# A change to a kernel

A Trainium2 kernel in raw Bass. Each change is traced through the code before it is run; then its result is given, and at the end why.

## The inputs

From the reference program:

~~~python
D_MODEL = 1024
BATCH = 1
SEQ = 256
DEPTH = 4
GRID_W = 64
CTX_LEN = 256
N_MIXERS = 3
EPS = 1e-6
NEG_INF = -1e30
ROPE_BASE = 10000.0
ADA_STD = 0.02
A_HEADS = 16
A_KV_HEADS = 4
A_HEAD_DIM = 64
A_WINDOW = 128
A_BLOCK = 128
A_WIDTH = A_HEADS * A_HEAD_DIM
A_KV_WIDTH = A_KV_HEADS * A_HEAD_DIM
A_IN = 2 * A_WIDTH + 2 * A_KV_WIDTH
B_HEADS = 8
B_NOPE = 128
B_ROPE = 64
B_VDIM = 128
B_Q_RANK = 256
B_KV_RANK = 128
B_BLOCK = 128
B_WIDTH = B_HEADS * B_VDIM
B_IN = B_Q_RANK + B_KV_RANK + B_ROPE + B_WIDTH
C_HEADS = 4
C_QK_DIM = 128
C_V_DIM = 256
C_QK_WIDTH = C_HEADS * C_QK_DIM
C_WIDTH = C_HEADS * C_V_DIM
C_CONV = 5
C_CHUNK = 128
C_IN = 2 * C_QK_WIDTH + 3 * C_WIDTH + 4 * C_HEADS
F_BIAS = 3.0
DEPTH_2 = 1
HEAD_DIM = 64
NSA_HEADS = 8
NSA_KV_GROUPS = 2
SWA_HEADS = 8
SWA_KV_GROUPS = 2
FOX_HEADS = 8
MIX_WIDTH = 8 * HEAD_DIM
N_BRANCH = 3
Q_BLOCK = 128
CMP_LEN = 32
CMP_STRIDE = 16
CMP_HIDDEN = 256
SLC_LEN = 64
SLC_TOPK = 8
NSA_WINDOW = 256
SWA_WINDOW = 128
def setup_inputs(seed=0):
    out = dict(first_inputs(seed))
    for name, value in second_inputs(seed + 1).items():
        if name != "x":
            out[name + "_2"] = value
    return out
def setup_inputs(seed=0):
    import zlib
    import numpy as np
    out = dict(_drawn_inputs(seed))
    spreads = {}
    factors = {'l0_sink': 8.0,
     'l1_g_qa': 3.462,
     'l3_sink': 8.0,
     'norm_mix_2': 3.319,
     'qk_gain_2': 5.247,
     'cmp_pos_2': 4.487,
     'sinks_2': 22.164,
     'conv_b_2': 6.197,
     'norm_ffn_2': 4.503}
    for name, (base, spread) in spreads.items():
        noise = np.random.default_rng([zlib.crc32(name.encode()), seed]).standard_normal(out[name].shape)
        drawn = base * np.exp(spread * noise) if base else spread * noise
        out[name] = jnp.asarray(drawn.astype(out[name].dtype))
    for name, factor in factors.items():
        out[name] = (out[name] * factor).astype(out[name].dtype)
    return out
~~~

## The kernel

This version passes the check below. Parts that the changes do not touch are left out, as marked.

~~~python
from contextlib import ExitStack
import numpy as np
import concourse.bass as bass
from concourse import mybir
F32 = mybir.dt.float32
ALU = mybir.AluOpType
ACT = mybir.ActivationFunctionType
AX_X = mybir.AxisListType.X
P = 128
D = 1024
DC = D // P
SEQ = 256
LT = SEQ // P
TILES = 2 * LT
HALF = 512
STRIP = 32
# ... lines 17 to 27 left out
A_HEADS, A_DIM = 16, 64
B_HEADS, B_NOPE, B_ROPE, B_V = 8, 128, 64, 128
B_QR, B_KVR = 256, 128
C_HEADS, C_QK, C_V, C_TAPS = 4, 128, 256, 5
# ... lines 32 to 36 left out
DOWN_PAIRS = [list(range(2 * _i, min(2 * _i + 2, FFC // 2))) for _i in range(DOWN_BLOCKS)]
# ... lines 38 to 45 left out
EARLY = 4
# ... lines 47 to 52 left out
LOWEST = -3.0e38
KINDS = ("window", "latent", "mlstm", "window")
# ... lines 55 to 62 stand in the diff
                     31: (0, 6, 8), 33: (1, 6, 8)},
                 1: {12: (0, 0, 2), 13: (0, 2, 4), 14: (1, 0, 2), 15: (1, 2, 4), 16: (0, 4, 8), 17: (1, 4, 6), 18: (1, 6, 8)},
                 2: {16: (0, 0, 2), 17: (0, 2, 3), 18: (0, 3, 4)},
                 3: {14: (0, 0, 3), 15: (0, 3, 6), 16: (1, 0, 3), 17: (1, 3, 6), 18: (0, 6, 8)}}
def weight_blocks():
    blocks = []
    blocks += [(f"0 {n}", BLOCK) for n in ("ada 2", "kv", "ada 3", "ada 0", "ada 1")]
    for layer, kind in enumerate(KINDS):
        if kind == "window":
            names = ("q0", "ada 4", "q1", "ada 5", "z0") if layer == 0 else ("q0", "q1", "kv", "z0")
            blocks += [(f"{layer} {n}", BLOCK) for n in names]
            blocks += [(f"{layer + (what == 'ada')} {what}{'' if what == 'z' else ' '}{i}", BLOCK) for what, i in BESIDE_BLOCKS[layer]]
# ... lines 75 to 94 left out
BLOCKS = weight_blocks()
BLOCK_AT = {name: i for i, (name, _) in enumerate(BLOCKS)}
# ... lines 97 to 132 left out
def group_stages():
    va = lambda n: ("va" * n)[:n]
    out = []
    for layer, kind in enumerate(KINDS):
        last = layer == len(KINDS) - 1
# ... lines 138 to 159 left out
        else:
            out += [(f"{layer} v", "a")] + last_turn + [(f"{layer} v", "a"), last_gate, (f"{layer} v", "aa")]
            out += [(f"{layer} gate logits", "v"), (f"{layer} gates", "v"), (f"{layer} quads", "vv"), gate, (f"{layer} quads", "vvv"), (f"{layer} cum", "v"), (f"{layer} z", "v"), (f"{layer} gT", "v"),
                    (f"{layer} z", "v" * 7)]
        if kind == "latent":
            out += [(stage, "v") for stage in beside_stages(layer)]
# ... lines 166 to 171 stand in the diff
            out += [(f"{layer} y1", "v")]
            if t:
# ... lines 174 to 178 left out
    owners = {"cum": "v", "hid": "a", "cumT": "v", "hidT": "a", "cmp begin": "v", "cmpT": "v", "sc": "v", "pT": "va", "m": "a", "br": "v"}
    for name, k, _ in branch_items():
        if name == "cmp" or (name in ("m", "sc") and k[1]):
            continue
        stage = "s branch" if name == "br" else "s cmp" if name == "cmp begin" else f"s {name}"
# ... lines 184 to 190 left out
for _stage, _owners in group_stages():
    STAGES.setdefault(_stage, []).extend(range(len(OWNERS), len(OWNERS) + len(_owners)))
    GROUP_STAGE += [_stage] * len(_owners)
    OWNERS += _owners
BESIDE_STAGES = [_n for _l in BESIDE for _n in beside_stages(_l)] + ["s m"]
# ... lines 196 to 202 stand in the diff
        BANK_OF.append(_last)
        BEFORE.append(None)
        continue
    if _stage.endswith(" late") and _stage != "0 late" or _g == STAGES["2 y0"][0]:
        BANK_OF.append(LATE_BANK)
        BEFORE.append(STAGES["2 y0"][0] if _stage == "3 late" else None)
        continue
# ... lines 210 to 216 stand in the diff
    BEFORE.append(_holder.get(_last))
    _holder[_last] = _g
# ... lines 219 to 223 left out
SLOT_OF = [Z_CHUNKS.index(c) for c in range(DC)]
# ... lines 225 to 239 left out
def build(nc, dram, out):
    with ExitStack() as ctx:
        def sbuf(name, shape):
            return ctx.enter_context(nc.sbuf_tensor(name, shape, F32))
        sems = {}
        def flag(name):
            if name not in sems:
                sems[name] = ctx.enter_context(nc.semaphore(name.replace(" ", "_")))
            return sems[name]
        ring = sbuf("ring", [P, RING, BLOCK])
        arena = sbuf("arena", [P, 8 * 4096])
        consts = sbuf("consts_sb", [P, 6 * P + 2 * SEQ])
        strip_sum = sbuf("strip_sum", [P, STRIP])
        masks = sbuf("masks_sb", [P, 4, HALF])
        vec = sbuf("vec", [P, N_VECTORS])
        gate_rows = sbuf("gate_rows", [P, 2, D])
        gate_turned = sbuf("gate_turned", [DC, 2, P])
        probs = sbuf("probs", [P, ROWS, HALF + 4])
        probs_t = sbuf("probs_t", [P, 2, HALF])
        key_bias = sbuf("key_bias", [P, 4])
        cond = sbuf("cond_sb", [P, DC, 2])
# ... lines 261 to 267 stand in the diff
        rstd = sbuf("rstd", [P, 80])
        power = sbuf("power", [P, 80])
        gates = sbuf("gates_sb", [P, TILES, 16])
        logf = sbuf("logf", [P, TILES, 8])
        gsum = sbuf("gsum", [P, TILES, 8])
        negf = sbuf("negf", [P, TILES, 8])
        table = sbuf("table_sb", [BUCKETS, 16])
        half_gain = sbuf("half_gain", [P, 16])
        region = lambda i, n=1: arena[:, 4096 * i:4096 * (i + n)]
        X, XN, HT, QT, KT, V, Z, R = (region(i) for i in range(8))
        tokens = lambda r, n=TILES: r[:, :n * D].rearrange("p (t d) -> p t d", t=n)
        feats = lambda r, w=HALF: r.rearrange("p (c t) -> p c t", t=w)
        x, xn, o, v, z = tokens(X), tokens(XN), tokens(XN), tokens(V), tokens(Z)
        y = v
        hT, qT, kT = feats(HT), feats(QT), feats(KT)
# ... lines 283 to 285 left out
        rows_of = {0: row_pairs(R), 1: row_pairs(XN), 3: row_pairs(R)}
        turned_of = {0: turned_pairs(KT[:, 2 * HALF:]), 1: turned_pairs(HT), 3: turned_pairs(KT[:, 2 * HALF:])}
        down = V[:, 0:4 * 384].rearrange("p (t n) -> p t n", t=TILES)
        rankT = XN[:, 0:3 * HALF].rearrange("p (c t) -> p c t", c=3)
# ... lines 290 to 295 left out
        token_sums = {layer: [quarter(r[:, 1024 * i:1024 * i + 1024]) for i in range(4)] for layer, r in ((0, Z), (1, QT), (2, R))}
        thirds = lambda r: [quarter(r[:, 1024 * i:1024 * i + 1024]) for i in range(3)]
# ... lines 298 to 303 stand in the diff
        grow = feats(R)
        gT, far_rows, far = probs_t[0:8, 0, :], probs_t[0:8, 1, 64:128].rearrange("p (a t) -> p a t", t=8), probs_t[:, 1, 0:64].rearrange("p (k t) -> p k t", k=8)
        near = XN.rearrange("p (u n) -> p u n", n=P)
        decay_rows = [[probs[:, 0, 0:HALF], probs[:, 1, 0:HALF]], [probs[:, 2, 0:HALF], probs_t[:, 0, :]], [HT[:, 0:HALF], HT[:, HALF:2 * HALF]]]
        decay_turned = HT[:, 2 * HALF:4 * HALF].rearrange("p (s n) -> p s n", s=2)
        oT = feats(R)
        neg_top, floor = logf, gsum
        shift_strip = probs_t[:, 1, 0:DC * STRIP].rearrange("p (k n) -> p k n", k=DC)
        gate_logits, small_logits = probs_t[0:16, 1, :], probs_t[:, 1, 0:SEQ]
        hT2 = HT[:, 0:2048].rearrange("p (c t) -> p c t", c=DC)
# ... lines 314 to 316 left out
        squares = [(X[:, 2048:4096], XN[:, 3200:3584]), (HT[:, 2048:4096], XN[:, 3584:3968])]
# ... lines 318 to 353 left out
        ident, turn, ones, upto, since = (cst(i) for i in range(5))
# ... lines 355 to 368 left out
        made, saved_v, saved_a = flag("made"), flag("saved_by_vector"), flag("saved_by_scalar")
# ... lines 370 to 392 left out
        for layer in (0, 1, 3):
# ... lines 394 to 471 left out
        for layer, kind in enumerate(KINDS):
# ... lines 473 to 491 left out
        for layer in (0, 1, 3):
# ... lines 493 to 504 left out
        def modulation_group(layer, which):
            return STAGES[f"{layer} {which}"][0]
# ... lines 507 to 510 left out
        def ring_block(name):
            i = BLOCK_AT[name]
            return ring[:, SLOT_AT[i], :], weights_in[SLOT_AT[i]], 16 * LOADS_IN_SLOT[i]
# ... lines 514 to 534 left out
        z_before, y_before, total, tanhs_before = {}, {}, 0, 0
        for layer in range(len(KINDS)):
# ... lines 537 to 554 left out
        def small_weights(b):
            return ring_block(f"s {SMALL[b]}")[0].rearrange("p (k n) -> p k n", k=DC)
        tokens_of = lambda t, j: hT2[:, 4 * j:4 * j + 4, rows(t)]
        small_token_sums = [XN[:, HALF * i:HALF * (i + 1)].rearrange("p (k n) -> p k n", n=P) for i in range(4)]
# ... lines 559 to 569 left out
            return [(mergedT[:, 4 * (i % 2):4 * (i % 2) + 4, rows(i // 2)], ps[:, :].rearrange("p (c t) -> p c t", c=4), 0.5, None)]
        def down_block(i):
# ... lines 572 to 578 stand in the diff
            def begin(g):
                assert g == groups_begun[0], (g, groups_begun, GROUP_STAGE[g])
                groups_begun[0] += 1
                return free_bank(g)
# ... lines 583 to 590 left out
            def weights(name):
                block_, arrived, value = ring_block(name)
                pe.wait_ge(arrived, value)
                return block_
            def project(g, pairs, out=None, stop_inc=True):
                ps = begin(g)
# ... lines 597 to 599 left out
                return last.then_inc(made, 1)
            def weights_done(name):
                block_free_at[BLOCK_AT[name]] = (made, groups_begun[0])
            def turn_group(g, sources):
# ... lines 604 to 609 left out
                last.then_inc(made, 1)
# ... lines 611 to 621 left out
            def half_modulation(half):
                g, w = modulation_group(0, f"scale{half}"), ring_block("0 ada 2")[0]
                pe.wait_ge(*((flag("first_half_in"), 16) if half == 0 else ring_block("0 ada 2")[1:]))
# ... lines 625 to 628 left out
            def half_turn(half):
                pe.wait_ge(saved_v, V_UPTO[modulation_group(0, f"scale{half}") + 1])
                ps = begin(modulation_group(0, f"scale{half} turn"))
                for j in range(2):
                    last = mm(ps[:, 2 * j:2 * j + 2], mod_row[:, rows(j)], strip_sum[:, 0:2], start=True, stop=True)
                last.then_inc(made, 1)
            def modulation_products(layer, i):
                which, blocks = modulation_of(layer, i)
                g, slot = modulation_group(layer, which), 2 * (EARLY - 1 - blocks.index(i))
                if i == blocks[0]:
                    free_bank(g)
                if i == blocks[-1]:
                    begin(g)
                w = weights(f"{layer} ada {i}")
                for k in range(DC):
                    strip = slice(STRIP * (k % 4), STRIP * (k % 4 + 1))
                    last = mm(bank[BANK_OF[g]][strip, :], cond_strip[:, k, slot:slot + STRIP], w[:, k * HALF:(k + 1) * HALF],
                              start=(i == blocks[0] and k < 4), stop=(i == blocks[-1] and k >= 4), tile_position=(0, strip.start))
                if i == blocks[-1]:
                    last.then_inc(made, 1)
                    weights_done(f"{layer} ada {i}")
                else:
# ... lines 651 to 656 stand in the diff
                for k in range(DC):
                    strip = slice(STRIP * (k % 4), STRIP * (k % 4 + 1))
                    last = mm(ps[strip, :], cond_strip[:, k, 2 * EARLY - 4:2 * EARLY - 4 + STRIP], w[:, k * HALF:(k + 1) * HALF],
                              start=(k < 4), stop=False, tile_position=(0, strip.start))
                last.then_inc(modulation_made, 1)
                modulations.append((layer, 5))
                block_free_at[BLOCK_AT[f"{layer} ada 5"]] = (modulation_made, len(modulations))
                pe.wait_ge(flag("unit_ready"), 1)
                pe.wait_ge(flag("late_sums_ready"), layer)
# ... lines 666 to 672 stand in the diff
                g, n = modulation_group(layer, turn_name(which)), 2 * len(MODULATION[layer][which])
                pe.wait_ge(saved_v, V_UPTO[modulation_group(layer, which) + 1])
                ps = begin(g)
                for j in range(4):
                    last = mm(ps[:, n * j:n * j + n], mod_row[:, rows(j)], strip_sum[:, 0:n], start=True, stop=True)
                last.then_inc(made, 1)
            def beside_step(layer, i):
# ... lines 680 to 686 left out
                if i in turns:
                    modulation_turn(layer + 1, "early")
                if layer in FIRST_OUTPUTS and i in FIRST_OUTPUTS[layer]:
                    first_outputs(layer, *FIRST_OUTPUTS[layer][i])
            def first_outputs(layer, t, a, b):
# ... lines 692 to 701 left out
                for slot in range(a, b):
                    if layer != 2:
                        done = 2 * t + slot // 4 if layer == 1 else slot // 2 * tiles + t
                        pe.wait_ge(w_saved, first_pair[layer] // 2 + done + 1)
# ... lines 706 to 708 left out
                if b == DC:
                    last.then_inc(made, 1)
            def z_products(layer, tiles, i, chunks):
# ... lines 712 to 719 left out
                if chunks[-1] == DC - 1:
                    last.then_inc(made, 1)
                    if i % 4 == 3:
                        weights_done(f"{layer} z{Z_CHUNKS[i] // 4}")
            def merge_products(j, chunks):
# ... lines 725 to 731 left out
                if chunks[-1] == DC - 1:
                    last.then_inc(made, 1)
                    if j % 2:
                        weights_done(f"s m{j // 2}")
            def strips(g, pairs, n):
                ps = begin(g)
                for k, (a, b) in enumerate(pairs):
                    strip = slice(STRIP * (k % 4), STRIP * (k % 4 + 1))
                    last = mm(ps[strip, 0:n], a, b, start=(k < 4), stop=(k >= len(pairs) - 4), tile_position=(0, strip.start))
                last.then_inc(made, 1)
            def cumulated():
# ... lines 743 to 746 left out
                mm(ps[:, 8:16], upto, logf[:, 1, :], start=False, stop=True).then_inc(made, 1)
            def cumulated_turn():
# ... lines 749 to 753 left out
                last.then_inc(made, 1)
# ... lines 755 to 759 left out
            def hidden_turn(w):
# ... lines 761 to 764 left out
                last.then_inc(made, 1)
            def compressed():
# ... lines 767 to 775 left out
                last.then_inc(made, 1)
                weights_done("s cmp_w2")
            def compressed_scores(part):
# ... lines 779 to 791 left out
                if part == SC_PARTS - 1:
                    last.then_inc(made, 1)
# ... lines 794 to 902 left out
            def attend_window(layer):
# ... lines 904 to 934 left out
                def outputs(k):
# ... lines 936 to 951 left out
                    for e in range(2):
                        value = slice(A_DIM * (q["kv"] + e), A_DIM * (q["kv"] + e + 1))
# ... lines 954 to 1019 left out
            def seven_products(layer, b, at_product=None, between=None):
# ... lines 1021 to 1059 left out
                product(6, part_of(hT, 1, 1), t4).then_inc(made, 1)
                weights_done(f"{layer} {QUADS[layer][b]}")
            def output_projection(layer, tiles):
                groups, src = y_groups(layer), oT if KINDS[layer] == "mlstm" else qT
                chunk = lambda k: SLOT_OF[k] if KINDS[layer] == "window" else k
                for half in range(2):
                    w = weights(f"{layer} out{half}")
                    for t in range(tiles):
# ... lines 1068 to 1075 left out
                        if half == 0 and t < (1 if KINDS[layer] == "mlstm" else 2):
                            done = max(b for g, _, b in FIRST_OUTPUTS[layer].values() if g == t)
                            if done < DC:
                                first_outputs(layer, t, done, DC)
# ... lines 1080 to 1085 stand in the diff
                    if layer < 3 and half:
                        late_modulation(layer + 1)
            def first_turn(c, tiles):
                ps = bank[BANK_OF[STAGES["0 hT"][c]]]
                for t in tiles:
                    last = nc.tensor.transpose(ps[:, rows(t)], xn[:, t, rows(c)], ident)
                return last
            def last_turns(chunks):
                for c in chunks:
                    begin(STAGES["0 hT"][c])
                    first_turn(c, (TILES - 1,)).then_inc(made, 1)
            def key_products(c, chunks):
                g, w = STAGES["0 qkv"][c], ring_block("0 kv")[0]
# ... lines 1099 to 1107 left out
                if chunks[-1] == DC - 1:
                    last.then_inc(made, 1)
# ... lines 1110 to 1113 left out
            def key_bias_turn():
# ... lines 1115 to 1118 left out
                last.then_inc(made, 1)
            def value_products(chunks):
                w = weights("0 kv")
                for k in chunks:
                    pe.wait_ge(flag("shifted_by_scalar") if k % 2 else flag("shifted_by_vector"), k // 2 + 1)
                    for t in range(TILES):
# ... lines 1125 to 1131 left out
                        if k == DC - 1:
                            last.then_inc(made, 1)
# ... lines 1134 to 1172 left out
            for layer, kind in enumerate(KINDS):
# ... lines 1174 to 1233 left out
                else:
# ... lines 1235 to 1257 left out
                    last.then_inc(made, 1)
# ... lines 1259 to 1272 left out
            def small_products(b, which):
# ... lines 1274 to 1276 left out
                for i in which:
# ... lines 1278 to 1299 left out
                    last.then_inc(made if i == 6 else small_made, 1)
# ... lines 1301 to 1320 left out
            last.then_inc(made, 1)
# ... lines 1322 to 1367 left out
            for f, g in enumerate(groups):
                gated_products(f, begin(g), rows(1) if f < 2 else slice(0, SEQ)).then_inc(made, 1)
# ... lines 1370 to 1409 left out
        def _(dve):
            vec_op = nc.vector
            steps = flag("vector_step")
            taken = [0]
            def step(ins):
                taken[0] += 1
                return ins.then_inc(steps, 1)
            def settle():
                dve.wait_ge(steps, taken[0])
            def wait_made(g):
                dve.wait_ge(made, g + 1)
# ... lines 1421 to 1434 left out
            def save_modulation(layer, which):
                ps = wait_made(modulation_group(layer, which))
                half = {"scale0": 0, "scale1": 1}.get(which[:6])
                if half is not None and "turn" in which:
                    at = slice(8 + 2 * half, 10 + 2 * half)
                    vec_op.tensor_tensor(mod[:, at, :], ps[:, 0:4].rearrange("p (j r) -> p j r", r=2),
                                         vcol("0 b_ada")[:, at].unsqueeze(2).broadcast_to([P, 2, 2]), ALU.add).then_inc(saved_v, 1)
                elif "turn" not in which:
                    n = HALF if half is None else SEQ
                    vec_op.tensor_copy(mod_row[:, 0:n], ps[:, 0:n]).then_inc(saved_v, 1)
                else:
                    blocks = MODULATION[layer]["early" if which == "turn" else which[:-5]]
                    at, n = slice(4 * blocks[0], 4 * blocks[-1] + 4), len(blocks)
                    vec_op.tensor_tensor(mod[:, at, :].rearrange("p (i j) r -> p i j r", j=4),
                                         ps[:, 0:8 * n].rearrange("p (j i r) -> p i j r", i=n, r=2),
                                         vcol(f"{layer} b_ada")[:, at].rearrange("p (i j) -> p i j", j=4).unsqueeze(3)
                                         .broadcast_to([P, n, 4, 2]), ALU.add).then_inc(saved_v, 1)
# ... lines 1452 to 1458 left out
            def scale_columns(layer):
                dve.wait_ge(saved_v, V_UPTO[modulation_group(layer, "turn") + 1])
                vec_op.scalar_tensor_tensor(mod[:, 8:16, :], mod[:, 8:16, :], 1.0,
                                            vcol(f"{layer} g_pre").unsqueeze(2).broadcast_to([P, 8, 2]), ALU.add, ALU.mult)\
                    .then_inc(flag("mod_ready"), 1)
                dve.wait_ge(flag("mod_ready"), layer)
            def first_scale(part):
                dve.wait_ge(saved_v, V_UPTO[modulation_group(0, f"scale{part} turn") + 1])
# ... lines 1467 to 1471 left out
            def add_shift():
                dve.wait_ge(saved_v, V_UPTO[modulation_group(0, "shift turn") + 1])
# ... lines 1474 to 1482 left out
            def scale_gates(layer):
                dve.wait_ge(saved_v, V_UPTO[modulation_group(layer, "late turn") + 1])
# ... lines 1485 to 1492 left out
            def normalise(root, t):
                dve.wait_ge(flag("roots_done"), root_at[f"{root} {t}"])
                vec_op.tensor_scalar(xn[:, t, :], x[:, t, :], rstd[:, t:t + 1], None, ALU.mult).then_inc(flag("normed"), 1)
# ... lines 1496 to 1527 left out
            def attend_window(layer):
# ... lines 1529 to 1548 left out
                def save_output(k):
                    q = pairs[2 * k]
                    dve.wait_ge(w_out, k0 + k + 1)
                    if layer == 1:
                        heads = slice(q["h"], q["h"] + 4)
# ... lines 1554 to 1556 left out
                    vec_op.tensor_tensor(
                        qT[:, 2 * q["q"]:2 * q["q"] + 2, rows(q["t"])],
                        o_bank[(k0 + k) % 2][:, 0:2 * P].rearrange("p (c t) -> p c t", c=2),
# ... lines 1560 to 1565 stand in the diff
                        rotate(8 + i, 9 + i)
                    if 1 <= i <= n:
# ... lines 1568 to 1639 left out
            def save_branch(i):
                (m, half, t), g = branch_of[i], STAGES["s branch"][i]
                cols = slice(HALF * half, HALF * (half + 1))
# ... lines 1643 to 1646 left out
                vec_op.scalar_tensor_tensor(dst, merge[m][t][:, cols], 1.0, ps[:, :], ALU.add, ALU.mult).then_inc(saved_v, 1)
# ... lines 1648 to 1715 left out
            def finish_log_forget(rows_of, target, value):
                dve.wait_ge(flag("softplus"), value)
                dve.wait_ge(flag("forget_ready"), value)
# ... lines 1719 to 1731 left out
            def combine(layer, b, between):
                at, g, scale = FIRST_QUAD[layer] + b, STAGES[f"{layer} quads"][b], QUAD_SCALE[layer]
                first, total, other = pair_of(first_part), pair_of(part_sum), pair_of(other_sum)
# ... lines 1735 to 1745 left out
                add(total, 2, first, 0).then_inc(parts_v, 1)
                between("second")
                dve.wait_ge(parts_made, 6 * at + 4)
                add(other, 3, total, 2).then_inc(parts_v, 1)
                between("third")
                dve.wait_ge(parts_made, 6 * at + 5)
                add(total, 4, total, 3).then_inc(parts_v, 1)
                add(target(1, 1), 3, total, 4).then_inc(parts_v, 1)
# ... lines 1754 to 1757 left out
                dve.wait_ge(made, g + 1)
                add(target(1, 0), 6, total, 4).then_inc(saved_v, 1)
                between("last")
            def mlstm(layer):
# ... lines 1762 to 1869 left out
                def products(i):
# ... lines 1871 to 1873 left out
                    for d in range(2):
                        row, cols = decay_rows[i % 3][d], q["used"][d]
# ... lines 1876 to 1878 left out
                def reciprocals(i):
                    q, s = decay[i], 2 * i % SLOTS
                    sums, out = stat[:, 2, s:s + 2], stat[:, 3, s:s + 2]
# ... lines 1882 to 1887 left out
                def both_directions(i):
                    q, s = decay[i], 2 * i % SLOTS
                    d = 1 - q["base"]
                    base, other, cols = decay_rows[i % 3][q["base"]], decay_rows[i % 3][d], q["used"][d]
# ... lines 1892 to 1894 left out
                def save_output(i):
                    q = decay[i]
                    cols = slice(C_V * q["h"], C_V * (q["h"] + 1))
# ... lines 1898 to 1900 left out
                def normalise_head(j):
                    t, h = j // C_HEADS, j % C_HEADS
                    dve.wait_ge(flag("roots_done"), root_at[f"{layer} head {j}"])
                    cols = slice(C_V * h, C_V * (h + 1))
                    vec_op.scalar_tensor_tensor(o[:, t, cols], o[:, t, cols], rstd[:, 16 + 4 * t + h:17 + 4 * t + h],
                                                z[:, t, cols], ALU.mult, ALU.mult).then_inc(flag("heads_normed"), 1)
# ... lines 1907 to 1923 left out
                                     half_gain[:, 0:4].unsqueeze(2).broadcast_to([P, 4, P]), ALU.mult).then_inc(saved_v, 1)
            def halves(region_, tiles):
# ... lines 1926 to 1948 stand in the diff
                    half, t = i // tiles, i % tiles
                    ps = wait_made(groups[i])
                    dve.wait_ge(flag("y_squared"), y_before[layer] + i + 1)
                    cols = slice(HALF * half, HALF * (half + 1))
                    vec_op.tensor_tensor(y[:, t, cols], ps[:, :], gate_rows[:, t // LT, cols], ALU.mult).then_inc(saved_v, 1)
                dve.wait_ge(flag("gate_rows_in"), 16 * (layer + 1))
                for t in range(tiles):
# ... lines 1956 to 1961 stand in the diff
                    gated(tiles + t)
                    if layer == 3 and t:
# ... lines 1964 to 1970 left out
                    if layer < 3 and t == tiles - 1:
                        save_modulation(layer + 1, "late")
# ... lines 1973 to 1975 left out
            settle()
            dve.wait_ge(flag("strip_cleared"), 1)
            vec_op.tensor_scalar(cond_strip[:, :, 2 * EARLY - 2:2 * EARLY], cond[:, :, :], 0.5, None, ALU.mult).then_inc(flag("cond_ready"), 1)
# ... lines 1979 to 1989 left out
            for layer, kind in enumerate(KINDS):
# ... lines 1991 to 2040 left out
                elif kind == "latent":
# ... lines 2042 to 2081 left out
                    wait_saved(dve, f"{layer} v")
                    dve.wait_ge(flag("z_gated"), 8)
# ... lines 2084 to 2090 stand in the diff
            vec_op.tensor_tensor(rev, ps[0:16, 0:384], rev_mask, ALU.add).then_inc(saved_v, 1)
            save("s p", second_inputs, range(0, 1))
# ... lines 2093 to 2115 left out
            def combine_small(b, between):
# ... lines 2117 to 2144 left out
                dve.wait_ge(made, STAGES["s small quads"][b] + 1)
# ... lines 2146 to 2197 left out
            for i, g in enumerate(groups_of("s out")):
                t, half = i // 2, i % 2
                cols = slice(HALF * half, HALF * (half + 1))
                ps = wait_made(g)
                vec_op.tensor_tensor(x[:, t, cols], x[:, t, cols], ps[:, :], ALU.add).then_inc(saved_v, 1)
# ... lines 2203 to 2210 left out
            def subtract_down(i):
                n, w = len(DOWN_PAIRS[i]), down_block(i)
                t1, t2, t4 = (r[:, 0:n, :] for r in down_sums[i % 2])
                _, arrived, value = ring_block(f"s down{i}")
                dve.wait_ge(arrived, value)
# ... lines 2216 to 2271 left out
        def _(sc):
            act_op = nc.scalar.activation
            def wait_made(g):
                sc.wait_ge(made, g + 1)
# ... lines 2276 to 2287 left out
            def square_x(t):
                act_op(xn[:, t, :], x[:, t, :], ACT.Square, accum_out=sq[:, t:t + 1]).then_inc(flag("squares_made"), 1)
# ... lines 2290 to 2297 left out
            def add_shift():
                sc.wait_ge(saved_v, V_UPTO[modulation_group(0, "shift turn") + 1])
# ... lines 2300 to 2384 left out
            def square_compressed():
                wait_saved(sc, "s cmp")
                act_op(hid[0:30, 0, 0:DIM2], kc, ACT.Square, accum_out=sq[0:30, 76:77]).then_inc(flag("kc_squared"), 1)
# ... lines 2388 to 2405 left out
            def softplus(target, logits, value):
                sc.wait_ge(flag("forget_ready"), value)
                at = flag("softplus_step")
                act_op(target, logits, ACT.Abs).then_inc(at, 1)
                sc.wait_ge(at, 2 * value - 1)
                act_op(target, target, ACT.Exp, scale=-1.0).then_inc(at, 1)
                sc.wait_ge(at, 2 * value)
# ... lines 2413 to 2495 left out
                    last = act_op(oT[:, 4 + j, rows(t)], ps[:, rows(j)], ACT.Identity, bias=0.0, scale=half_gain[:, 4 + j:5 + j])
                last.then_inc(saved_a, 1)
# ... lines 2498 to 2509 stand in the diff
                    if half:
                        sc.wait_ge(flag("x_done"), x_before[layer] + t + 1)
# ... lines 2512 to 2514 left out
            for layer, kind in enumerate(KINDS):
# ... lines 2516 to 2524 left out
                if kind == "window":
# ... lines 2526 to 2528 left out
                    if not layer:
                        sc.wait_ge(saved_v, V_UPTO[STAGES["0 bias turn"][0] + 1])
# ... lines 2531 to 2621 left out
        def _(pool):
            steps = flag("gpsimd_step")
            taken = [0]
            def step(ins):
                taken[0] += 1
                ins.then_inc(steps, 1)
                pool.wait_ge(steps, taken[0])
# ... lines 2629 to 2631 left out
                nc.gpsimd.tensor_tensor(rstd[:, a:b], rstd[:, a:b], power[:, a:b], ALU.pow).then_inc(flag("roots_done"), 1)
            def load_masks(which):
# ... lines 2634 to 2642 stand in the diff
            def root_of_x(name):
                squares[0] += 1
# ... lines 2645 to 2648 left out
            def weight_differences(layer, b):
                at, (block_, arrived, value) = FIRST_QUAD[layer] + b, ring_block(f"{layer} {QUADS[layer][b]}")
                w = block_.rearrange("p (k n) -> p k n", k=DC)
                t1, t2, t4 = weight_sums[layer][b]
                pool.wait_ge(arrived, value)
# ... lines 2654 to 2659 left out
            def last_difference(layer, b):
# ... lines 2661 to 2663 left out
                if b:
                    pool.wait_ge(made, STAGES[f"{layer} quads"][b - 1] + 1)
                pool.wait_ge(sums_made, 4 * at + 2)
                nc.gpsimd.tensor_tensor(t4, part_of(w, 0, 1), t2, ALU.subtract).then_inc(sums_made, 1)
            def swap_pairs(first, last):
                for i in range(first, last):
                    ready, value, src = swaps[i]
                    slot = i % SWAPS
                    pool.wait_ge(ready, value)
# ... lines 2673 to 2699 left out
            for layer, kind in enumerate(KINDS):
                if layer == 3:
                    pool.wait_ge(made, STAGES["3 hT"][-1] + 1)
                    pool.dma_start(rev_hot, dram["rev_hot"]).then_inc(flag("rev_in"), 16)
                    pool.dma_start(rev_mask, dram["rev_mask"]).then_inc(flag("rev_in"), 16)
                if kind == "window":
                    if layer == 0:
                        pool.wait_ge(saved_v, V_UPTO[STAGES["0 bias turn"][0] + 1])
# ... lines 2708 to 2763 left out
            def small_differences(b):
                w, (_, arrived, value) = small_weights(b), ring_block(f"s {SMALL[b]}")
                t1, t2, t4 = small_sums[b % 2]
                pool.wait_ge(arrived, value)
                if b >= 2:
                    pool.wait_ge(made, STAGES["s small quads"][b - 2] + 1)
# ... lines 2770 to 2814 left out
            def subtract_down(i):
                w, (_, arrived, value) = down_block(i), ring_block(f"s down{i}")
                pool.wait_ge(arrived, value)
# ... lines 2818 to 2826 left out
        def _(sp):
# ... lines 2828 to 2833 left out
            for i, (name, used) in enumerate(BLOCKS):
                slot, before = SLOT_AT[i], PREVIOUS[i]
                if before in block_free_at:
                    used_by, value = block_free_at[before]
                    sp.wait_ge(used_by, value)
                elif before is not None:
                    sp.wait_ge(flag("down_used"), before - BLOCK_AT["s down0"] + 1)
# ... lines 2841 to 2857 left out
            for i, (t, half) in enumerate(((0, 0), (0, 1), (1, 1), (1, 0))):
                cols = slice(HALF * half, HALF * (half + 1))
                sp.wait_ge(flag("out_ready"), i + 1)
                sp.dma_start(out[0, rows(t), cols], x[:, t, cols]).then_inc(flag("out_written"), 16)
# ... lines 2862 to 2869 left out
def lay_out_weights(w):
    out = {}
    for layer, kind in enumerate(KINDS):
# ... lines 2873 to 2898 left out
    at, cols = 0, {}
# ... lines 2900 to 2902 left out
        cols[n] = w_in[:, at:at + k]
# ... lines 2904 to 2920 left out
        at = slice(2 * P * i, 2 * P * (i + 1))
# ... lines 2922 to 2931 left out
    for layer in range(len(KINDS)):
# ... lines 2933 to 2953 left out
def shape_constants():
    eye = np.eye(P, dtype=np.float32)
    turn = np.zeros((P, P), np.float32)
# ... lines 2957 to 3008 left out
~~~

## The check

Each version is built for the chip and then run in the instruction-level simulator with its race detector on. The run must end, and the outputs must be finite and agree with the reference within bounds. A version can fail by a data race, a semaphore race, a deadlock, NaN or inf, wrong values, a read of memory that it has not written, or a refusal by the build. The simulator fills memory that was never written with NaN and refuses most reads of bytes that still belong to an earlier tile.

## Change 1, to the kernel above

~~~diff
--- before.py
+++ after.py
@@ -55,8 +55,7 @@
 NEXT = (1, 2, 3, "s")
 MODULATION_STEPS = [("ada", _i, 8, _at) for _i, _at in enumerate((0, 1, 3, 7))] + [("turn", 0, 0, 11)]
 LATENT_STEPS = [("ada", _i, 8, _at) for _i, _at in enumerate((0, 1, 2, 8))] + [("turn", 0, 0, 10)]
-BESIDE = {0: [("z", 1, 4, 0), ("z", 2, 4, 2), ("z", 3, 4, 4), ("ada", 0, 8, 6), ("ada", 1, 8, 9), ("z", 4, 4, 10),
-              ("z", 5, 4, 14), ("z", 6, 4, 16), ("ada", 2, 8, 18), ("z", 7, 4, 19), ("ada", 3, 8, 22), ("turn", 0, 0, 24)],
+BESIDE = {0: [("z", 1, 4, 0), ("z", 2, 4, 2), ("z", 3, 4, 4), ("z", 4, 4, 8), ("z", 5, 4, 12), ("z", 6, 4, 16), ("z", 7, 4, 20)],
           1: LATENT_STEPS, 2: MODULATION_STEPS, 3: [("z", _i, 4, 2 * _i - 2) for _i in range(1, 8)]}
 BESIDE_BLOCKS = {0: [("ada", 0), ("ada", 1), ("z", 1), ("ada", 2), ("ada", 3)], 3: [("z", 1)]}
 FIRST_OUTPUTS = {0: {25: (0, 0, 2), 26: (0, 2, 4), 27: (1, 0, 2), 28: (1, 2, 4), 29: (0, 4, 6), 30: (1, 4, 6),
@@ -166,6 +165,8 @@
         if kind == "mlstm":
             out += [(f"{layer + 1} early", "v"), (f"{layer + 1} turn", "v")]
             out += [(f"{layer} oT", va(6)), (f"{layer} y0", "vv"), (f"{layer} oT", "va"), (f"{layer} y0", "vv")]
+        elif layer == 0:
+            out += [("0 y0", "vvv"), ("1 early", "v"), ("0 y0", "v"), ("1 turn", "v")]
         else:
             out += [(f"{layer} y0", "v" * q_tiles)]
         for t in range(q_tiles):
@@ -196,7 +197,7 @@
 BESIDE_STAGES += [f"s {_n}" for _n in ("cum", "hid", "cumT", "hidT", "cmp", "cmpT", "sc", "pT")]
 BESIDE_GROUPS = [_g for _n in BESIDE_STAGES for _g in STAGES[_n]] + STAGES["s branch"][:8]
 BESIDE_GROUPS += STAGES["2 oT"][:6] + STAGES["0 y0"][:2] + STAGES["1 y0"][:2] + STAGES["2 y0"][:2] + STAGES["3 y0"][:2]
-LATE_BANK, ONE_BANK = 4, [f"0 z{_i}" for _i in range(4, 8)]
+LATE_BANK = 4
 BANK_OF, BEFORE, _holder, _last = [], [], {}, -1
 for _g, _stage in enumerate(GROUP_STAGE):
     if _stage.endswith("quads"):
@@ -210,7 +211,7 @@
     if _g < len(START_BANKS):
         _last = START_BANKS[_g]
     elif _g in BESIDE_GROUPS:
-        _last = _last if _stage in ONE_BANK else (_last + 1) % 2
+        _last = (_last + 1) % 2
     else:
         _last = 2 if _stage in ("0 y0", "1 y0") and GROUP_STAGE[_g - 1] == _stage and _last < 2 else (_last + 1) % BANKS
     BANK_OF.append(_last)
@@ -261,7 +262,7 @@
         mod = sbuf("mod", [P, 24, 2])
         mod_row = sbuf("mod_row", [P, HALF])
         neg_sink = sbuf("neg_sink", [P, A_HEADS])
-        unit = sbuf("unit", [P, STRIP + 1])
+        unit = sbuf("unit", [P, STRIP + 2 * EARLY])
         cond_strip = sbuf("cond_strip", [P, DC, STRIP + 2 * EARLY - 2])
         stat = sbuf("stat", [P, 5, SLOTS])
         sq = sbuf("sq", [P, 80])
@@ -298,6 +299,9 @@
         weight_sums = {0: [thirds(KT[:, 1024:4096])] * 2, 1: [thirds(KT)] * 2, 2: [thirds(r) for r in (KT, KT, KT, XN, XN)]}
         z_opened = [probs[:, i, 0:HALF] for i in range(2)]
         modulation_sums = [probs[:, r, 0:HALF] for r in range(2)]
+        early_sums = [[XN[:, HALF * (2 * i + r):HALF * (2 * i + r + 1)] for r in range(2)] for i in range(EARLY)]
+        unit_row = lambda m: unit[:, 2 * EARLY - 1 - m:2 * EARLY - 1 - m + STRIP]
+        no_row = unit[:, 2 * EARLY:]
         first_part, part_sum, other_sum = probs[:, 2, 0:HALF], probs_t[:, 0, :], probs_t[:, 1, :]
         qk_tanh = probs[:, :, 0:HALF]
         og = tokens(KT)
@@ -572,7 +576,9 @@
             n = len(DOWN_PAIRS[i])
             return ring_block(f"s down{i}")[0][:, 0:2 * D * n].rearrange("p (a k h n) -> p a k h n", a=n, k=2, h=2)
         block = ctx.enter_context(nc.Block())
-        block_free_at, groups_begun, modulations = {BLOCK_AT[f"{_l} ada 4"]: (flag("late_sums_ready"), _l) for _l in range(1, 4)}, [0], []
+        groups_begun, modulations = [0], []
+        block_free_at = {BLOCK_AT[f"{_l} ada 4"]: (flag("late_sums_ready"), _l) for _l in range(1, 4)}
+        block_free_at |= {BLOCK_AT[f"1 ada {_i}"]: (flag("early_sums_ready"), _i + 1) for _i in range(EARLY)}
         @block.tensor
         def _(pe):
             mm = nc.tensor.matmul
@@ -651,6 +657,21 @@
                     last.then_inc(modulation_made, 1)
                     modulations.append((layer, i))
                     block_free_at[BLOCK_AT[f"{layer} ada {i}"]] = (modulation_made, len(modulations))
+            def early_modulation():
+                ps = begin(modulation_group(1, "early"))
+                pe.wait_ge(flag("unit_ready"), 1)
+                pe.wait_ge(flag("early_sums_ready"), EARLY)
+                for i, sums in enumerate(early_sums):
+                    for half in range(2):
+                        for r in range(2):
+                            strip, cols = slice(STRIP * (2 * half + r), STRIP * (2 * half + r + 1)), slice(SEQ * half, SEQ * half + SEQ)
+                            if i == 0:
+                                last = mm(ps[strip, :], no_row if half else unit_row(r), sums[r], start=True, stop=False,
+                                          tile_position=(0, strip.start))
+                            else:
+                                last = mm(ps[strip, cols], unit_row(2 * i + r), sums[r][:, cols], start=False, stop=(i == EARLY - 1),
+                                          tile_position=(0, strip.start))
+                last.then_inc(made, 1)
             def late_modulation(layer):
                 g, w = modulation_group(layer, "late"), weights(f"{layer} ada 5")
                 ps = begin(g)
@@ -666,7 +687,7 @@
                 for half in range(2):
                     for r in range(2):
                         strip, cols = slice(STRIP * (2 * half + r), STRIP * (2 * half + r + 1)), slice(SEQ * half, SEQ * half + SEQ)
-                        last = mm(ps[strip, cols], unit[:, 1 - r:1 - r + STRIP], modulation_sums[r][:, cols],
+                        last = mm(ps[strip, cols], unit_row(r), modulation_sums[r][:, cols],
                                   start=False, stop=True, tile_position=(0, strip.start))
                 last.then_inc(made, 1)
             def modulation_turn(layer, which):
@@ -1080,6 +1101,10 @@
                         else:
                             project(groups[half * tiles + t],
                                     [(src[:, chunk(k), rows(t)], w[:, k * HALF:(k + 1) * HALF]) for k in range(DC)])
+                        if layer == 0 and half == 0 and t == 2:
+                            early_modulation()
+                        if layer == 0 and half == 0 and t == 3:
+                            modulation_turn(1, "early")
                         if half and t:
                             turn_tile(f"{NEXT[layer]} hT", t - 1, 4 * (layer + 1))
                     weights_done(f"{layer} out{half}")
@@ -1560,6 +1585,8 @@
                         zT[:, q["h"] // 2:q["h"] // 2 + 3:2, rows(q["t"])], ALU.mult).then_inc(w_saved, 1)
                 for i in range(n + QUAD_OUT):
                     beside_step(layer, i)
+                    if layer == 0 and 1 <= i <= EARLY * DC:
+                        early_sum(i - 1)
                     if i < n:
                         row_maximum(i)
                     if layer == 0 and i < 2:
@@ -1926,23 +1953,28 @@
                 def outputs(i, ps):
                     return [(region_[:, i % tiles, HALF * (i // tiles):HALF * (i // tiles + 1)], ps[:, :], None, None)]
                 return outputs
+            def add_chunk(w, k, totals, done):
+                for r in range(2):
+                    chunk, by = w[:, k * HALF:(k + 1) * HALF], cond_strip[:, k, 2 * EARLY - 2 + r:2 * EARLY - 1 + r]
+                    if k == 0:
+                        step(vec_op.tensor_scalar(totals[r], chunk, by, None, ALU.mult))
+                    elif (k, r) == (DC - 1, 1):
+                        settle()
+                        vec_op.scalar_tensor_tensor(totals[r], chunk, by, totals[r], ALU.mult, ALU.add).then_inc(done, 1)
+                    else:
+                        dve.wait_ge(steps, taken[0] - 1)
+                        step(vec_op.scalar_tensor_tensor(totals[r], chunk, by, totals[r], ALU.mult, ALU.add))
             def late_sums(layer, chunks):
                 w, arrived, value = ring_block(f"{layer} ada 4")
                 dve.wait_ge(arrived, value)
                 if chunks[0] == 0 and layer == 3:
                     dve.wait_ge(d_turned, len(decay))
                 for k in chunks:
-                    for r in range(2):
-                        total, chunk, by = modulation_sums[r], w[:, k * HALF:(k + 1) * HALF], cond_strip[:, k, 2 * EARLY - 2 + r:2 * EARLY - 1 + r]
-                        if k == 0:
-                            step(vec_op.tensor_scalar(total, chunk, by, None, ALU.mult))
-                            continue
-                        if (k, r) == (DC - 1, 1):
-                            settle()
-                            vec_op.scalar_tensor_tensor(total, chunk, by, total, ALU.mult, ALU.add).then_inc(flag("late_sums_ready"), 1)
-                        else:
-                            dve.wait_ge(steps, taken[0] - 1)
-                            step(vec_op.scalar_tensor_tensor(total, chunk, by, total, ALU.mult, ALU.add))
+                    add_chunk(w, k, modulation_sums, flag("late_sums_ready"))
+            def early_sum(at):
+                w, arrived, value = ring_block(f"1 ada {at // DC}")
+                dve.wait_ge(arrived, value)
+                add_chunk(w, at % DC, early_sums[at // DC], flag("early_sums_ready"))
             def residual(layer, tiles):
                 groups = y_groups(layer)
                 def gated(i):
@@ -1956,6 +1988,10 @@
                     if KINDS[layer] == "mlstm" and t == 2:
                         save_heads(3)
                     gated(t)
+                    if layer == 0 and t > 1:
+                        save_modulation(1, ("early", "turn")[t - 2])
+                        if t == 3:
+                            scale_columns(1)
                     if layer < 3 and t in (1, 2):
                         late_sums(layer + 1, range(4 * t - 4, 4 * t))
                 for t in range(tiles):
@@ -2084,7 +2120,7 @@
                     attend_window(layer)
                 else:
                     mlstm(layer)
-                if layer < 3:
+                if 0 < layer < 3:
                     scale_columns(layer + 1)
                 residual(layer, tiles)
             ps = wait_made(STAGES["s rev"][0])
@@ -2498,12 +2534,13 @@
             def squares_of_y(layer, tiles):
                 for i, g in enumerate(y_groups(layer)):
                     half, t = i // tiles, i % tiles
-                    if half == 0 and t == 0 and layer < 3:
+                    if (half, t) == (int(layer == 0), 0) and layer < 3:
                         sc.wait_ge(flag("mod_ready"), layer + 1)
                     if KINDS[layer] == "mlstm" and half == 0 and t == 2:
                         save_heads(3)
                     ps = wait_made(g)
-                    act_op(xn[:, t, HALF * half:HALF * (half + 1)], ps[:, :], ACT.Square,
+                    unused = HT[:, HALF * t:HALF * (t + 1)] if (layer, half) == (0, 0) else xn[:, t, HALF * half:HALF * (half + 1)]
+                    act_op(unused, ps[:, :], ACT.Square,
                            accum_out=sq[:, 4 + 2 * t + half:5 + 2 * t + half]).then_inc(flag("y_squared"), 1)
                     if half and t:
                         save_tile(layer + 1, t - 1)
@@ -2634,9 +2671,9 @@
                 pool.dma_start(masks[:, :, :].rearrange("p s k -> p (s k)"), dram["masks"][which]).then_inc(flag("masks_in"), 16)
             step(nc.gpsimd.memset(probs_t[:, 1, :], 0.0))
             nc.gpsimd.memset(cond_strip[:, :, :], 0.0).then_inc(flag("strip_cleared"), 1)
-            step(nc.gpsimd.memset(unit[:, 0:1], 0.0))
-            step(nc.gpsimd.memset(unit[:, 2:STRIP + 1], 0.0))
-            nc.gpsimd.memset(unit[:, 1:2], 1.0).then_inc(flag("unit_ready"), 1)
+            step(nc.gpsimd.memset(unit[:, 0:2 * EARLY - 1], 0.0))
+            step(nc.gpsimd.memset(unit[:, 2 * EARLY:], 0.0))
+            nc.gpsimd.memset(unit[:, 2 * EARLY - 1:2 * EARLY], 1.0).then_inc(flag("unit_ready"), 1)
             step(nc.gpsimd.memset(power[:, :], -0.5))
             step(nc.gpsimd.memset(sq[:, 76:80], 0.0))
             squares = [0]
~~~

### Trace

1. Hunks in order.
- `BESIDE[0]` loses its four `ada` entries and the `turn`; z4..z7 start at 8, 12, 16, 20.
- `group_stages` gives layer 0 the order y0 ×3, "1 early", y0, "1 turn".
- `ONE_BANK` goes, and the z groups alternate banks.
- `unit` widens from 33 to 40 columns.
- `early_sums` takes 8 × 512 columns of XN; `unit_row` and `no_row` are views of `unit`.
- `block_free_at` frees "1 ada i" on `early_sums_ready` i+1.
- `early_modulation` is added on TensorE; `late_modulation` uses `unit_row`.
- The output projection calls the early group and its turn.
- VectorE attention calls `early_sum`; `add_chunk` is factored out.
- `residual` saves early and turn, then runs `scale_columns(1)`.
- The ScalarE `mod_ready` wait moves to half 1, and its half 0 dump goes to HT.
- The memsets of `unit` change.

2. Rows of `unit`. The one is at column 7. `unit_row(m)` is `unit[:, 7-m:39-m]`, so the one falls at row m. m=0 gives 7:39, m=7 gives 0:32, both inside 40. `no_row` is 8:40, 32 zero columns. The memsets cover 0:7, 8:40 and 7:8, so nothing is unwritten. The first two use `step`, which waits, and `unit_ready` comes on the last. `late_modulation` now gets 7:39 and 6:38, again placing rows 0 and 1. The growth is 28 bytes a partition; the total cannot be formed from the printed lines.

3. Does the early product equal the old one? The old slot was `2 * (EARLY - 1 - index)` with cond at columns 6:8, so block i went to rows 2i and 2i+1. The new row is `unit_row(2 * i + r)`, the same. The sum over k is now per partition with `by = cond_strip[:, k, 6+r]`, and the all-ones column sums the partitions.

4. Is any column counted twice or missed? For i=0, half 0, strips 0 and 1 receive all 512 columns with `start=True`. For half 1, strips 2 and 3 receive zeros over 512 columns, also with `start=True`. For i=1 to i=3, strips 0 and 1 add columns 0:256, strips 2 and 3 add 256:512. `strip_sum` then adds the four strips, so each column has each block once. The PSUM page says `first_mm` clears bank × quadrant; each strip is its own quadrant and is started once. All 512 columns of rows 0..127 are written before `save_modulation` copies them. The zero product is harmless because the sums are finite.

5. `add_chunk` ordering. For k=0 both totals are written by `step`. For k=1, r=0 it waits `taken[0] - 1`, which covers the first total's previous write; r=1 then has one newer step, so its own older write is covered. Attention steps in between only raise `taken`. At k=7, r=1 `settle()` finishes everything before the update that increments `early_sums_ready`. Hence value i+1 means that every read of block i and every total is finished. The VectorE page warns that DRAIN does not make same-engine read-after-write safe; these waits supply it. Both tensor inputs start at partition 0, as does `by`.

6. Are all 32 calls made? `1 <= i <= EARLY * DC` runs at = 0, 1, ..., 31. `range(n + QUAD_OUT)` has left-out constants, but `FIRST_OUTPUTS[0]` has step 33, which implies at least 34 trips. At i=1 at=0, i=16 at=15 finishes block 1, i=32 at=31 finishes block 3.

7. Could the ring deadlock? Names run z0, 1 ada 0, 1 ada 1, z1, 1 ada 2, 1 ada 3, then the later blocks. RING and SLOT_AT are left out; take three slots as a trial. z1 follows z0, freed by TensorE once z3 ends, before z4 at step 8. 1 ada 2 follows 1 ada 0, freed at VectorE step 8; it is read from step 17. 1 ada 3 follows 1 ada 1, freed at step 16 and read from 25. A following out0 takes z1's slot after z7, which ends about step 21, and first outputs start at 25. That load sits behind a wait on VectorE step 16, which does not need TensorE step 25. No cycle appears.

8. Old waits of the removed blocks. `modulation_products(1, i)` incremented `modulation_made` and appended to `modulations` together; both go together, so later values in that list still agree. The early entries have their replacement in `block_free_at`.

9. Group order against `begin`'s assertion. y0[0] and y0[1] start at steps 25 and 27, after z7. Then t=2 gives y0[2] and early, t=3 gives y0[3] and turn. The list says the same. `beside_stages` is left out; derived from BESIDE it would drop early and turn from layer 0's beside section.

10. Banks. y0[2] takes bank 2, "1 early" the next, y0[3] and turn the ones after. `BANKS` is left out. If it reached bank 4, a rotating group could meet "1 late", whose `BEFORE` is None. But the old rotation would already have walked y1 and hT groups into 4 next to the late group, so a count of four fits. Then early is 3, y0[3] is 0, turn is 1. Each goes through `begin`, whose `free_bank(g)` uses `BEFORE`, that is, for turn and y0[3], y0[0] and y0[1], both saved by `gated(0)` and `gated(1)`. Neither save needs the later groups.

11. Cycle between TensorE, VectorE and ScalarE? VectorE `gated(2)` needs y0[2] made and `y_squared` for it, then saves early. The TensorE turn waits `V_UPTO[early + 1]`. `gated(3)` needs y0[3], issued before that turn. Then the turn is saved and `mod_ready` reaches 1. ScalarE does not ask for `mod_ready` until half 1, t=0, after all four half 0 squares. `late_sums(1)` at t=1 waits for its block, whose slot needs at most finished early sums. The chain runs forward. `saved_v` order y0[2], early, y0[3], turn equals the group order.

12. XN: can anything overwrite the sums, or do they overwrite a live reader? xn was transposed into hT before attention, and its products fed the scores VectorE waits for. TensorE reads the sums in `early_modulation`. The first later writer is ScalarE's half 1 dump, behind `mod_ready` ≥ 1, itself behind the saved turn and thus the early matmuls. `normalise` for layer 1 comes later still. A left-out use of XN inside layer 0 attention cannot be excluded.

13. HT dump, columns 0:2048. TensorE still reads hT for z products, but z7 precedes y0[0] in TensorE order, and the TensorE page says matmuls complete in order, so `wait_made(g)` covers those reads. Layer 1's hT tiles are written only after half 1 y groups; VectorE reaches them behind `y_squared` above 4. HT is closed in both directions.

14. z timing. z4 begins two steps sooner, z7 ends about one step later, still before step 25. The z saves and their waits are left out; `save_output` needs zT. Alternating banks asks only the ordinary bank wait.

15. Weighing. No printed line gives a fault. The riskiest new access is the use of all of XN for `early_sums` against ScalarE's dumps; `sc.wait_ge(flag("mod_ready"), layer + 1)` at half 1 together with the HT dump for half 0 closes it. What remains is the left-out bank count, other XN users and z waits. The forecast is a pass.

Verdict before the run: it passes the check (chance of passing: 82 in 100).

### Result

The version passed the check. It also gave the right result on a Trainium2 chip.

## Why change 1 passed

A near version deadlocked:

~~~text
DeadlockException: Deadlock detected!
simulate(): machine quiescent with 50 timeline(s) still parked — deadlock:
  core 0 I-10653: parked on SemWait { wait: SyncWait { sync_type: semaphore, id: 194, ant_name: Some("y_squared"), wait_mode: sem_ge_imm, wait_value: Some(5), wait_reg: None }, receive_overhead_ns: 35 }
  core 0 I-11410: parked on SemWait { wait: SyncWait { sync_type: semaphore, id: 108, ant_name: Some("made"), wait_mode: sem_ge_imm, wait_value: Some(43), wait_reg: None }, receive_overhead_ns: 0 }
[cut]
~~~

From that version to this one:

~~~diff
--- before.py
+++ after.py
@@ -2535,10 +2535,11 @@
                 for i, g in enumerate(y_groups(layer)):
                     half, t = i // tiles, i % tiles
-                    if half == 0 and t == 0 and layer < 3:
+                    if (half, t) == (int(layer == 0), 0) and layer < 3:
                         sc.wait_ge(flag("mod_ready"), layer + 1)
                     if KINDS[layer] == "mlstm" and half == 0 and t == 2:
                         save_heads(3)
                     ps = wait_made(g)
-                    act_op(xn[:, t, HALF * half:HALF * (half + 1)], ps[:, :], ACT.Square,
+                    unused = HT[:, HALF * t:HALF * (t + 1)] if (layer, half) == (0, 0) else xn[:, t, HALF * half:HALF * (half + 1)]
+                    act_op(unused, ps[:, :], ACT.Square,
                            accum_out=sq[:, 4 + 2 * t + half:5 + 2 * t + half]).then_inc(flag("y_squared"), 1)
                     if half and t:
~~~

The easiest break was the loop between ScalarE and VectorE. In layer 0 `mod_ready` now comes from `scale_columns(1)` inside `residual`, after `gated(3)`. Each `gated` waits for `y_squared` before its product, and ScalarE raises that flag in `squares_of_y`.

The near version asked for `mod_ready` at `half == 0 and t == 0`, before the first square. ScalarE then needs `scale_columns(1)`, which needs squares ScalarE has not made. Its run stopped with a wait for `y_squared` at 5 and one for `made` at 43. The message names neither engine. The 5 is likely a wait that needs the first half 1 square, downstream of the stopped ScalarE; the `made` wait is likely downstream too.

`(half, t) == (int(layer == 0), 0)` moves the wait behind all four half 0 squares, so `gated(0)` to `gated(3)` can finish.

Moving the wait alone would expose XN: a half 0 dump to `xn[:, 0, 0:512]` covers `early_sums[0][0]` before `early_modulation` need have read it (not run). `unused = HT[...]` prevents that, and half 1 dumps stand behind `mod_ready`. Earlier, `scale_columns` ran before `residual`, so the early wait was safe. The deciding rule, that a wait must not depend on increments the same queue issues later, comes from the code and the message.

The trace in hindsight. The forecast was right. Step 11 decided it: it followed `y_squared`, the saved turn and `mod_ready` around the loop and placed ScalarE's wait after four squares. Steps 12 and 13 closed the XN and HT dumps that go with it.

Step 7 rested on a trial of three ring slots, step 10 on a guess of four banks, and steps 12 and 14 left unseen XN users and the z waits open. The pass shows that none of these fails the check; it does not confirm either guessed count.

To carry over. When the producer of a flag moves later on one engine, walk every wait for that flag and check that none stands before an increment the producer now needs. If the wait is moved to suit, check which buffer writes it used to hold back.
